# A change to a kernel

A Trainium2 kernel in Tile. Each change is traced through the code before it is run; then its result is given, and at the end why.

## The inputs

From the reference program:

~~~python
D_MODEL = 1024
BATCH = 1
SEQ = 512
DEPTH = 2
N_MIXERS = 2
N_SSD = (DEPTH + 1) // 2
N_GMLP = DEPTH // 2
SSD_EXPAND = 2
SSD_INNER = SSD_EXPAND * D_MODEL
SSD_HEADDIM = 64
SSD_HEADS = SSD_INNER // SSD_HEADDIM
SSD_GROUPS = 8
SSD_STATE = 128
SSD_CONV_DIM = SSD_INNER + 2 * SSD_GROUPS * SSD_STATE
SSD_IN_DIM = 2 * SSD_INNER + 2 * SSD_GROUPS * SSD_STATE + SSD_HEADS
CONV_K = 4
CHUNK = 128
DT_MIN = 0.001
DT_MAX = 0.1
GMLP_INNER = 2 * D_MODEL
GMLP_GROUPS = 16
GMLP_GROUP_DIM = GMLP_INNER // GMLP_GROUPS
GMLP_CHUNK = 128
FFN_DIM = int(math.ceil((8 * D_MODEL / 3) / 256) * 256)
PLE_DIM = 256
RMS_EPS = 1e-6
LN_EPS = 1e-5
kernel_name = 'hybrid_ssd_gmlp_trunk'
_first_inputs = setup_inputs
_narrow_inputs = setup_inputs
~~~

The reference program's inputs, by name, type and shape:

~~~text
x: float32 [1, 512, 1024]
p: float32 [2, 1, 512, 256]
norm_mix: float32 [2, 1024]
norm_ffn: float32 [2, 1024]
ssd_w_in: float32 [1, 1024, 6176]
ssd_conv_w: float32 [1, 4, 4096]
ssd_conv_b: float32 [1, 4096]
ssd_dt_bias: float32 [1, 32]
ssd_a_log: float32 [1, 32]
ssd_d: float32 [1, 32]
ssd_norm_w: float32 [1, 2048]
ssd_w_out: float32 [1, 2048, 1024]
gmlp_w_in: float32 [1, 1024, 4096]
gmlp_b_in: float32 [1, 4096]
gmlp_ln_w: float32 [1, 2048]
gmlp_ln_b: float32 [1, 2048]
gmlp_w_s: float32 [1, 16, 128, 128]
gmlp_b_s: float32 [1, 16, 128]
gmlp_w_out: float32 [1, 2048, 1024]
ffn_w_gate: float32 [2, 1024, 2816]
ffn_w_up: float32 [2, 1024, 2816]
ffn_w_down: float32 [2, 2816, 1024]
ple_w_proj: float32 [2, 256, 1024]
ple_norm: float32 [2, 1024]
ple_gate_norm: float32 [2, 1024]
ple_w_gate: float32 [2, 1024, 1024]
final_norm: float32 [1024]
~~~

## The kernel

This version passes the check below. Parts that the changes do not touch are left out, as marked.

~~~python
from contextlib import ExitStack
import concourse.bass as bass
import concourse.tile as tile
from concourse import mybir
from concourse.masks import make_identity
from concourse._compat import with_exitstack
F32 = mybir.dt.float32
F32R = mybir.dt.float32r
AF = mybir.ActivationFunctionType
# ... lines 10 to 15 stand in the diff
NCH = 4
SI = 2048
RMS_EPS = 1e-6
LN_EPS = 1e-5
PRI = 400
# ... lines 21 to 63 stand in the diff
def trunk(ctx: ExitStack, tc: tile.TileContext, x, p, norm_mix, norm_ffn, ssd_w_in, ssd_conv_w,
          ssd_conv_b, ssd_dt_bias, ssd_a_log, ssd_d, ssd_norm_w, ssd_w_out, gmlp_w_in, gmlp_b_in,
          gmlp_ln_w, gmlp_ln_b, gmlp_w_s, gmlp_b_s, gmlp_w_out, ffn_w_gate, ffn_w_up, ffn_w_down,
          ple_w_proj, ple_norm, ple_gate_norm, ple_w_gate, final_norm, out):
    nc = tc.nc
    act = nc.scalar.activation
    tt = nc.vector.tensor_tensor
    stt = nc.vector.scalar_tensor_tensor
# ... lines 72 to 78 stand in the diff
    names = iter(range(10**6))
    BUFS = {"zs": 4, "acc": 2, "xsT": 4, "BT": 1, "CT": 2, "Btok": 1, "xdt": 2, "xdd": 1,
            "prev": 1, "x3": 1, "csb": 4, "cbm": 1, "u": 2, "sq": 2, "rs": 2}
    def work(tag, dt=F32):
        return wk.tile([P, S], dt, tag=tag, name=f"{tag}_{next(names)}", bufs=BUFS[tag])
    def slot(tag, dt=F32):
        return hp.tile([P, S], dt, tag=tag, name=f"{tag}_{next(names)}")
    sets = ["x", "g"]
    def xslot(k):
        return slot(f"{sets[0]}h{k}", F32R), slot(f"{sets[0]}l{k}", F32R)
    def gslot(k):
# ... lines 90 to 153 stand in the diff
    make_identity(nc, ident)
    ones = cp.tile([P, P], F32, name="ones")
    nc.vector.memset(ones, 1.0)
    ones_r = cp.tile([P, P], F32R, name="ones_r")
    nc.vector.tensor_copy(ones_r, ones)
    U = cp.tile([P, P], F32, name="U")
    nc.gpsimd.memset(U, 1.0)
    nc.gpsimd.affine_select(out=U, in_=U, pattern=[[1, P]], compare_op=ALU.is_ge, fill=0.0, base=0, channel_multiplier=-1)
    Lm = work("x3")[:, :P]
# ... lines 163 to 166 left out
    eps5 = cp.tile([P, 1], F32, name="eps5")
    nc.vector.memset(eps5, LN_EPS)
    rowN, rowA, rowB, rowC = work("csb")[:, :P], work("Btok")[:, :P], work("cbm")[:, :P], work("prev")[:, :P]
    nc.scalar.dma_start(out=rowN[:16], in_=norm_mix.rearrange("i (b q) -> (i b) q", q=P))
    p_tok = [None, None]
    def load_p(i, t, q):
        for j in range(2):
            q.dma_start(
                out=t[j].rearrange("q (c d) -> q c d", d=256),
# ... lines 176 to 187 stand in the diff
    for dst, src in (((16, 32), norm_ffn.rearrange("i (b q) -> (i b) q", q=P)),
                     ((32, 64), ssd_conv_b[0].rearrange("(b q) -> b q", q=P)),
                     ((64, 80), ssd_norm_w[0].rearrange("(b q) -> b q", q=P)),
                     ((80, 96), ple_norm.rearrange("i (b q) -> (i b) q", q=P)),
                     ((112, 128), ple_gate_norm.rearrange("i (b q) -> (i b) q", q=P))):
        q.dma_start(out=rowB[dst[0] : dst[1]], in_=src)
    d2 = cp.tile([P, 2], F32, name="d2")
    q.dma_start(out=d2[96:112], in_=ssd_d[0].rearrange("(b h) -> b h", h=2))
    nc.vector.tensor_copy(rowB[96:112].rearrange("b (h e) -> b h e", e=64),
                          d2[96:112].unsqueeze(2).to_broadcast([16, 2, 64]))
    wdt = work("u")[:, : KD * 32].rearrange("p (k n) -> p k n", n=32)
    q.dma_start(out=wdt, in_=w_in0v[:, :, 6144:6176])
    dtb = cp.tile([P, 32], F32, name="dtb")
    q.dma_start(out=dtb, in_=ssd_dt_bias.partition_broadcast(P).rearrange("q o h -> q (o h)"))
    for dst, src in (((0, 8), final_norm.rearrange("(b q) -> b q", q=P)),
# ... lines 203 to 205 left out
        q.dma_start(out=rowC[dst[0] : dst[1]], in_=src)
    def tr(ps, src):
        nc.tensor.transpose(ps, src, ident)
    pcols = cp.tile([P, 4, P], F32, name="pcols")
    def mm3(ps, wh, wl, xh, xl, start, stop):
        mm(ps, wh, xh, start=start, stop=False)
        mm(ps, wh, xl, start=False, stop=False)
        mm(ps, wl, xh, start=False, stop=stop)
    def split(src, hi, lo):
        act(hi, src, AF.Copy)
        tt(lo, src, f32(hi), op=ALU.subtract)
    def stat(accum, eps, tag="BT"):
        hi, lo = work(tag, F32R), work("rs", F32R)
        split(accum, hi, lo)
        ps = bank()
        mm(ps, ones_r, lo, start=True, stop=False)
        mm(ps, ones_r, hi, start=False, stop=True)
        rs = work("rs")
        act(rs, ps, AF.Sqrt, bias=eps)
        nc.vector.reciprocal(rs, rs)
        return rs
    def rstd_tok(accum, eps=eps6):
        t = wk.tile([P, NCH, 2], F32, tag="rt", name=f"rt_{next(names)}", bufs=4)
        ps = bank()
        for c in range(NCH):
            mm(ps[:, 2 * c : 2 * c + 2], accum[:, c * P : (c + 1) * P], ones[:, :2], start=True, stop=True)
# ... lines 232 to 235 left out
    def on_rows(t, copy=nc.scalar.copy):
        ps = bank()
        for c in range(NCH):
            tr(ps[:, c * P : (c + 1) * P], t[:, c, 0:1].to_broadcast([P, P]))
        rs = work("rs")
        copy(rs, ps)
        return rs
    def embed_p(i, spare):
        for kb in range(2):
            ps = bank()
# ... lines 246 to 253 stand in the diff
            m = len(E)
            ps = bank()
            for k, (ph, pl) in enumerate(spare):
# ... lines 257 to 271 stand in the diff
        for m in range(KD):
            stt(E[m], E[m], pcol(80 + m), rs, op0=ALU.mult, op1=ALU.mult)
    def sq_accum(src, accum, k, scale=1.0 / 32):
        sq = work("sq")
        act(sq, src, AF.Square, scale=scale)
        if accum is None:
            return sq
        nc.gpsimd.tensor_tensor(sq, sq, accum, op=ALU.add)
        return sq
    def pcol(n):
        return pcols[:, 1, n : n + 1]
    def pcolC(n):
        return pcols[:, 2, n : n + 1]
    def pcolN(n):
        return pcols[:, 3, n : n + 1]
    def to_columns(j, rows, n):
        ps = bank()
        nc.tensor.transpose(ps[:, :n], rows[:n], ident[:n, :n])
        nc.vector.tensor_copy(pcols[:, j, :n], ps[:, :n])
    H = [None] * KD
    Xh, Xl = [None] * KD, [None] * KD
# ... lines 293 to 296 left out
    E, spare = [], [[slot(f"gl{2 * j + n}", F32R) for n in range(2)] for j in (1, 2)]
    embed_p(0, spare)
    for c in range(NCH):
        one = slice(c, c + 1)
        stt(slot("gl6"), x_tok[c][0], 1.0 / DM, x_tok[c][0], op0=ALU.mult, op1=ALU.mult, accum_out=ss2[:, c, 0:1])
    ple_products(spare, E)
    for c in range(NCH):
        one = slice(c, c + 1)
        act(slot("gl7"), x_tok[c][1], AF.Square, scale=1.0 / 32, accum_out=ss2[:, c, 1:2])
        tt(ss[:, one], ss2[:, c, 0:1], ss2[:, c, 1:2], op=ALU.add)
    for k in range(KD):
        ps = bank()
        for c in range(NCH):
            tr(ps[:, c * P : (c + 1) * P], x_tok[c][k // 4][:, (k % 4) * P : (k % 4 + 1) * P])
        H[k] = slot(f"h{k}")
        act(H[k], ps, AF.Copy)
# ... lines 313 to 315 left out
    rs = on_rows(rtok, nc.vector.tensor_copy)
    ple_products(spare, E)
    for k in range(KD):
        t = slot(f"gl{6 + k % 2}") if k % 4 < 2 else work("acc")
        stt(t, H[k], pcolN(k), rs, op0=ALU.mult, op1=ALU.mult)
        Xh[k], Xl[k] = xslot(k)
        act(Xh[k], t, AF.Copy)
        (nc.gpsimd if k in (3, 5, 7) else nc.vector).tensor_tensor(Xl[k], t, f32(Xh[k]), op=ALU.subtract)
    class Norm:
        def __init__(self, col, swap=False):
            self.col, self.accum, self.tok, self.rs = col, None, None, None
            if swap:
                nonlocal Xh, Xl
                Xh, Xl = [None] * KD, [None] * KD
                sets.reverse()
        def block(self, k):
            w = self.col(k)
            Xh[k], Xl[k] = xslot(k)
            act(Xh[k], H[k], AF.Identity, scale=w)
            stt(Xl[k], H[k], w, f32(Xh[k]), op0=ALU.mult, op1=ALU.subtract)
            self.accum = sq_accum(H[k], self.accum, k)
        def rstd(self):
            if self.rs is None:
                self.rs = stat(self.accum, eps6)
            return self.rs
    def gemm(n, KB, hi, lo, evac, outer=0, tick=None, ahead=None):
        m = 0
        while m < n:
            cnt = outer if m == 0 and outer > 1 else 1
            us = W.get(cnt, ahead)
            pss = [bank() for _ in range(cnt)]
            for k in range(KB):
                if tick is not None and k % (KB // 2 // cnt) == 0:
                    tick()
                for (wh, wl), ps in zip(us, pss):
                    mm3(ps, wh[:, k], wl[:, k], hi[k], lo[k], k == 0, k == KB - 1)
            for ps in pss:
                evac(m, ps)
                m += 1
    def conv_silu(b, ps, dst):
        a = work("acc")
        act(a, ps, AF.Identity, scale=pcols[:, 0, 96 + b : 97 + b], bias=pcol(32 + b))
# ... lines 358 to 361 left out
    GH, GL = [None] * KD, [None] * KD
# ... lines 363 to 387 left out
    def ssd(g):
        d = grp.pop(g)
        BT, CT, xsT, zs = d["B"], d["C"], d["xs"], d["zs"]
# ... lines 391 to 405 left out
        def y(c):
# ... lines 407 to 409 left out
            for b in range(2):
                o = slice(b * 256 + cc * P, b * 256 + (cc + 1) * P)
                for h2 in range(2):
                    hh = 2 * b + h2
                    half, l, f = slice(h2 * 64, (h2 + 1) * 64), slice(hh * P, (hh + 1) * P), slice(hh * 64, (hh + 1) * 64)
# ... lines 415 to 418 left out
        def tail(c2):
            cols = slice(c2 * 256, (c2 + 1) * 256)
# ... lines 421 to 431 left out
        ps = bank()
        for c in range(NCH):
            mm(ps[:, sl[c]], BT[:, sl[c]], CT[:, sl[c]], start=True, stop=True)
        cbm = work("cbm")
        tt(cbm.rearrange("q (c l) -> q c l", l=P), ps.rearrange("q (c l) -> q c l", l=P),
           U.unsqueeze(1).to_broadcast([P, NCH, P]), op=ALU.mult)
        ps = bank()
        for c in range(NCH):
            tr(ps[:, sl[c]], BT[:, sl[c]])
        Btok = work("Btok")
        act(Btok, ps, AF.Copy)
        xdt = []
        for c2 in range(2):
            ps = bank()
            for cc in range(2):
                for b in range(2):
                    tr(ps[:, cc * 256 + b * P : cc * 256 + (b + 1) * P], xsT[b][:, sl[2 * c2 + cc]])
            t = work("xdt")
            tt(v4(t), v4(ps), hb(dt, g, 2 * c2, 2 * c2 + 2), op=ALU.mult)
            xdt.append(t)
        x01, p01, x3 = work("xdd"), work("prev"), work("x3")
        nc.gpsimd.tensor_tensor(v4(x01), v4(xdt[0]), hb(dec, g, 0, 2), op=ALU.mult)
        nc.gpsimd.tensor_tensor(v3(x3[:, :256]), v3(xdt[1][:, :256]), hc(dec, g, 2), op=ALU.mult)
        xdd = [x01[:, :256], x01[:, 256:], x3[:, :256]]
        prev = [p01[:, :256], p01[:, 256:], x3[:, 256:]]
        for c in range(NCH):
            tt(heads(lm[c]), heads(lm[c]), cbm[:, sl[c]].unsqueeze(1).to_broadcast([P, 4, P]), op=ALU.mult)
            if c:
                nc.gpsimd.tensor_tensor(heads(cte[c]), heads(cte[c]), CT[:, sl[c]].unsqueeze(1).to_broadcast([P, 4, P]), op=ALU.mult)
        yield 3
        pst = [bank(), bank()]
        for c in range(3):
            mm(pst[c // 2][:, (c % 2) * 256 : (c % 2 + 1) * 256], Btok[:, sl[c]], xdd[c], start=True, stop=True)
        nc.vector.tensor_copy(prev[0], pst[0][:, :256])
        for c in (1, 2):
            nc.gpsimd.tensor_tensor(v3(prev[c]), v3(prev[c - 1]), hc(cd, g, c), op=ALU.mult)
            tt(prev[c], prev[c], pst[c // 2][:, (c % 2) * 256 : (c % 2 + 1) * 256], op=ALU.add)
        yield 2
# ... lines 470 to 472 left out
        yield 2
# ... lines 474 to 476 left out
        accum = sq_accum(us[1], sq_accum(us[0], None, 0, scale=1.0 / 16), 1, scale=1.0 / 16)
        yield 6
        rs = stat(accum, eps5, "sq")
        for b in range(2):
            k = 2 * (g % 4) + b
            GH[k], GL[k] = gslot(k)
            stt(us[b], us[b], pcol(64 + 2 * g + b), rs, op0=ALU.mult, op1=ALU.mult)
            split(us[b], GH[k], GL[k])
    def add_h(m, ps):
        tt(H[m], H[m], ps, op=ALU.add)
# ... lines 487 to 493 left out
    gemm(2, KD, Xh, Xl, first_bc, outer=2, ahead=0)
    alog = work("Btok")[:, :32]
    q.dma_start(out=alog, in_=ssd_a_log.partition_broadcast(P).rearrange("q o h -> q (o h)"))
    dtT = work("csb")
    ps = bank()
    for k in range(2):
        for n, x_ in enumerate((Xh, Xl)):
            for j in range(4):
                mm(ps[j * 32 : (j + 1) * 32], wdt[:, 2 * j + k], f32(x_[2 * j + k]), start=k + n == 0, stop=k + n == 2)
    nc.vector.tensor_copy(dtT, ps)
    gemm(1, KD, Xh, Xl, xs)
    ps_dt = bank()
    for c in range(NCH):
        tr(ps_dt[:, c * P : (c + 1) * P], dtT[:, c * P : (c + 1) * P])
    def ct(name):
# ... lines 509 to 515 stand in the diff
        tt(v, v, quarters[:, :, j], op=ALU.add)
    act(s_, v, AF.Abs)
    act(e_, s_, AF.Exp, scale=-1.0)
    nc.vector.tensor_scalar_add(s_, e_, 2.0)
    nc.vector.reciprocal(s_, s_)
    tt(s_, s_, e_, op=ALU.mult)
    tt(s2, s_, s_, op=ALU.mult)
    nc.vector.tensor_scalar_mul(dt, s2, 2.0 / 17)
    for n in (15, 13, 11, 9, 7, 5, 3, 1):
        stt(dt, dt, 2.0 / n, s_ if n == 1 else s2, op0=ALU.add, op1=ALU.mult)
    stt(dt, v, 0.0, dt, op0=ALU.max, op1=ALU.add)
    act(alog, alog, AF.Exp)
    stt(da, dt, -1.0, alog.unsqueeze(1).to_broadcast([P, NCH, 32]), op0=ALU.mult, op1=ALU.mult)
    cs, ecs, dec, cd = ct("cs"), ct("ecs"), ct("dec"), ct("cd")
    cs_dram = ctx.enter_context(tc.tile_pool(name="dr", bufs=1, space=bass.MemoryType.DRAM)).tile([2, NCH, 32, P], F32, name="cs_dram")
    def decays():
        ps = bank()
        flat = [t.rearrange("q c h -> q (c h)") for t in (da, cs, ecs, dec, cd)]
        for j, mat in enumerate((U, Lm, ones)):
            mm(ps[:, j * P : (j + 1) * P], mat, flat[0], start=True, stop=True)
# ... lines 536 to 538 left out
    def spread():
        for j, t in enumerate((cs, ecs)):
            ps = bank()
            for c in range(NCH):
                nc.tensor.transpose(ps[:32, c * P : (c + 1) * P], t[:, c], ident)
            csT = work("csb")
            nc.vector.tensor_copy(csT[:32], ps[:32])
            nc.sync.dma_start(out=cs_dram[j].rearrange("c h l -> h c l"), in_=csT[:32].rearrange("h (c l) -> h c l", l=P))
    gemm(1, KD, Xh, Xl, lambda m, ps: xs(1, ps))
    gemm(1, KD, Xh, Xl, lambda m, ps: z(0, ps))
    gemm(1, KD, Xh, Xl, lambda m, ps: z(1, ps))
    decays()
    running = []
    def tick():
        for r in list(running):
            r[0] -= 1
            if r[0] == 0:
                r[0] = next(r[1], None)
                if r[0] is None:
# ... lines 558 to 560 left out
    def tock():
        for g in list(grp):
            if 12 * g + begin.get(g, 10) == now[0]:
                running.append([1, ssd(g)])
        now[0] += 1
        tick()
    now[0] = 12
    for g in range(1, 8):
        bc, xs, z = in_proj(g)
        for b, evac in enumerate((bc, bc, xs, xs, z, z)):
            gemm(1, KD, Xh, Xl, lambda m, ps: evac(b % 2, ps), tick=tock)
            if g == 1 and b == 0:
                spread()
            if g == 5 and b == 1:
                gemm(8, 8, GH, GL, add_h)
    gemm(8, 6, GH, GL, add_h, outer=2, tick=tick)
    while running:
        tick()
    nf = Norm(lambda k: pcol(16 + k))
    for m2 in range(2):
        (wh, wl), = W.get()
        pss = [bank() for _ in range(4)]
        for mi, ps in enumerate(pss):
            sl = slice(mi * P, (mi + 1) * P)
            for k in range(2):
                mm3(ps, wh[:, k, sl], wl[:, k, sl], GH[6 + k], GL[6 + k], k == 0, k == 1)
# ... lines 587 to 597 stand in the diff
                    a = work("acc")
                    tt(a, ps, rs, op=ALU.mult)
                    s = work("zs")
# ... lines 601 to 619 stand in the diff
            tt(a, ps, norm.rstd(), op=ALU.mult)
            s = work("zs")
            act(s, a, AF.Sigmoid)
            nc.gpsimd.tensor_tensor(s, s, E[m], op=ALU.mult)
            tt(H[m], H[m], s, op=ALU.add)
# ... lines 625 to 641 stand in the diff
                tr(ps[:, gg * P : (gg + 1) * P], ws_raw[j][:, gg * P : (gg + 1) * P])
            tt(wsT[j].rearrange("s (g t) -> s g t", t=P), ps.rearrange("s (g t) -> s g t", t=P),
               U.unsqueeze(1).to_broadcast([P, 4, P]), op=ALU.mult)
        yield
        for j in range(4):
            ps = bank()
            mm(ps, ones, wsT[j], start=True, stop=True)
# ... lines 649 to 659 stand in the diff
    V = [[None] * 4 for _ in range(NCH)]
    stats = cp.tile([P, NCH, 4, 6], F32, name="stats")
    mv = cp.tile([P, NCH, 2], F32, name="mv")
    for n in range(4):
        pss = [bank() for _ in range(NCH)]
        for kk in range(4):
            (wh, wl), = W.get()
            if n == 0 and kk == 3:
                nm1.tok = rstd_tok(nm1.accum)
            for k2 in range(2):
                k = 2 * kk + k2
                for c in range(NCH):
                    sl = slice(c * P, (c + 1) * P)
                    mm3(pss[c], Xh[k][:, sl], Xl[k][:, sl], wh[:, k2], wl[:, k2], k == 0, k == KD - 1)
        rs = nm1.rstd()
        for c in range(NCH):
            t = work("acc")
            stt(t, pss[c], nm1.tok[:, c, 0:1], binb[n], op0=ALU.mult, op1=ALU.add)
            V[c][n] = slot(f"e{4 * n + c}") if n < 2 else work("zs" if n == 2 else "xsT")
# ... lines 679 to 685 left out
    for n in range(4):
        for c in range(NCH):
            nc.vector.tensor_scalar(V[c][n], V[c][n], mv[:, c, 0:1], sd[:, c : c + 1], op0=ALU.subtract, op1=ALU.mult)
    nf1 = Norm(lambda k: pcol(24 + k))
    for half in range(2):
        us = []
        def on_u(m, ps):
            a = work("acc")
            tt(a, ps, rs, op=ALU.mult)
            us.append(work("u"))
            act(us[-1], a, AF.Gelu, bias=pcolC(8 + half * 8 + m))
            if m:
                mix(m - 1)
        def mix(m):
            g = half * 8 + m
            j, gg = g // 4, g % 4
            uu = us[m]
            pm = bank()
            for c in range(NCH):
                mm(pm[:, c * P : (c + 1) * P], V[c][j][:, gg * P : (gg + 1) * P], wsT[j][:, gg * P : (gg + 1) * P], start=True, stop=True)
            mx = work("BT" if m % 2 else "CT")
            stt(mx.rearrange("d (c t) -> d c t", t=P), pm.rearrange("d (c t) -> d c t", t=P), pcolC(24 + g),
                bsb[j][:, gg * P : (gg + 1) * P].unsqueeze(1).to_broadcast([P, NCH, P]), op0=ALU.mult, op1=ALU.add)
            nc.gpsimd.tensor_tensor(mx, mx, uu, op=ALU.mult)
            GH[m], GL[m] = gslot(m)
            split(mx, GH[m], GL[m])
        gemm(8, KD, Xh, Xl, on_u)
        mix(7)
        def on_out(m, ps):
            add_h(m, ps)
# ... lines 716 to 727 stand in the diff
    def rms_tok(dst, n, c0=0, c1=NCH):
        tt(dst[:, c0:c1], sums[:, n, c0:c1, 0], sums[:, n, c0:c1, 1], op=ALU.add)
        act(dst[:, c0:c1], dst[:, c0:c1], AF.Sqrt, bias=eps6)
        nc.vector.reciprocal(dst[:, c0:c1], dst[:, c0:c1])
    def embed_tok():
        (ph, pl) = zip(*spare)
        for nt in range(2):
            (wh, wl), = W.get()
            for c in range(NCH):
                sl = slice(c * P, (c + 1) * P)
                ps = bank()
                for k in range(2):
                    mm3(ps, ph[k][:, sl], pl[k][:, sl], wh[:, k], wl[:, k], k == 0, k == 1)
                nc.vector.tensor_copy(E[c][nt], ps)
                act(work("sq"), ps, AF.Square, scale=1.0 / 32, accum_out=sums[:, 0, c, nt : nt + 1])
    def embed_finish():
        rms_tok(rte, 0)
        for c in range(NCH):
# ... lines 746 to 757 stand in the diff
        embed_finish()
        yield
    ffn(nf1, npg1.block, embed())
    h_tok = [[slot(f"xh{2 * c + nt}") for nt in range(2)] for c in range(NCH)]
    def transpose_h(nt):
        for c in range(NCH):
            ps = bank()
            for kk in range(4):
                tr(ps[:, kk * P : (kk + 1) * P], H[4 * nt + kk][:, c * P : (c + 1) * P])
            act(h_tok[c][nt], ps, AF.Copy)
    def on_gate_tok(c, nt, ps, o, n, last):
        g = work("zs")[:, :n]
        act(g, ps[:, o : o + n], AF.Sigmoid, scale=rtok2[:, c, 0:1])
        if last:
            act(rte[:, :1], g[:, :1], AF.Sqrt)
        ge = work("xsT")[:, :n]
        h = h_tok[c][nt][:, o : o + n]
        tt(ge, g, E[c][nt][:, o : o + n], op=ALU.mult)
        tt(h, h, ge, op=ALU.add)
        dst = sums[:, 1, c, nt : nt + 1]
        if nt and (c == 2 or last):
            stt(work("sq")[:, :n], h, 1.0 / DM, h, op0=ALU.mult, op1=ALU.mult, accum_out=dst)
        else:
            act(work("sq")[:, :n], h, AF.Square, scale=1.0 / 32, accum_out=dst)
        nc.gpsimd.tensor_tensor(h, h, wf[nt][:, o : o + n], op=ALU.mult)
    def norm_out(c0, c1):
        rms_tok(rtf, 1, c0, c1)
        for c in range(c0, c1):
            for n in range(2):
                o = slot(f"xl{2 * c + n}")
                if n and c == 3:
                    act(o, h_tok[c][n], AF.Identity, scale=rtf[:, c : c + 1])
                else:
                    nc.vector.tensor_scalar_mul(o, h_tok[c][n], rtf[:, c : c + 1])
                nc.sync.dma_start(out=out[0, c * P : (c + 1) * P, n * S : (n + 1) * S], in_=o)
    for nt in range(2):
        parts = [(c, 0, S) for c in range(NCH)]
        if nt:
            parts[-1:] = [(NCH - 1, 0, 256), (NCH - 1, 256, 256)]
        pss = [bank() for _ in parts]
        def products(i, kk, wh, wl):
            c, o, n = parts[i]
            sl, cols = slice(c * P, (c + 1) * P), slice(o, o + n)
            for k2 in range(2):
                k = 2 * kk + k2
                mm3(pss[i][:, cols], Xh[k][:, sl], Xl[k][:, sl], wh[:, k2, cols], wl[:, k2, cols], k == 0, k == KD - 1)
        first = 1 if nt else 4
        for kk in range(first):
            (wh, wl), = W.get()
            for i in range(len(parts)):
                products(i, kk, wh, wl)
        if nt == 0:
            rtok2 = rstd_tok(npg1.accum)
            transpose_h(0)
            transpose_h(1)
        us = W.get(4 - first) if nt else []
        for i, (c, o, n) in enumerate(parts):
            for kk, (wh, wl) in enumerate(us, first):
                products(i, kk, wh, wl)
            on_gate_tok(c, nt, pss[i], o, n, o > 0)
            if nt and c == 1:
                norm_out(0, 2)
            if nt and c == 3 and o == 0:
                s3 = sums[:, 1, 3]
                tt(s3[:, 0:1], s3[:, 0:1], s3[:, 1:2], op=ALU.add)
    norm_out(2, 3)
    norm_out(3, 4)
_INS = ['x', 'p', 'norm_mix', 'norm_ffn', 'ssd_w_in', 'ssd_conv_w', 'ssd_conv_b', 'ssd_dt_bias',
        'ssd_a_log', 'ssd_d', 'ssd_norm_w', 'ssd_w_out', 'gmlp_w_in', 'gmlp_b_in', 'gmlp_ln_w',
        'gmlp_ln_b', 'gmlp_w_s', 'gmlp_b_s', 'gmlp_w_out', 'ffn_w_gate', 'ffn_w_up', 'ffn_w_down',
        'ple_w_proj', 'ple_norm', 'ple_gate_norm', 'ple_w_gate', 'final_norm']
_OUTS = [((1, 512, 1024), 'float32')]
def kernel(**inputs):
# ... lines 831 to 837 left out
    for name in _INS:
        a = _np.ascontiguousarray(inputs[name])
        arrays[f"in_{name}_dram"] = a
        args.append(nc.dram_tensor(f"in_{name}_dram", a.shape, _mybir.dt.from_np(a.dtype), kind="ExternalInput").ap())
    for i, (shape, dtype) in enumerate(_OUTS):
        dt = _mybir.dt.from_np(_np.dtype(dtype))
        args.append(nc.dram_tensor(f"out_{i}_dram", shape, dt, kind="ExternalOutput").ap())
# ... lines 845 to 849 left out
~~~

## The check

Each version is built for the chip and then run in the instruction-level simulator with its race detector on. The run must end, and the outputs must be finite and agree with the reference within bounds. A version can fail by a data race, a semaphore race, a deadlock, NaN or inf, wrong values, a read of memory that it has not written, or a refusal by the build. The simulator fills memory that was never written with NaN and refuses most reads of bytes that still belong to an earlier tile. Tile gives a tile its slot at its first write; tiles of one tag take their slots in the order in which the code first writes them, while other ready work may be reordered; a deadlock over slots is found when the kernel is built.

## Change 1, to the kernel above

~~~diff
--- before.py
+++ after.py
@@ -10,6 +10,7 @@
 ALU = mybir.AluOpType
 P = 128
 S = 512
+HS = 256
 DM = 1024
 KD = DM // P
 FF = 2816
@@ -21,43 +22,70 @@
 def f32(ap):
     return ap.bitcast(F32)
 class Weights:
-    def __init__(self, tc, raw_pool, hl_pool, ahead=2):
-        self.tc, self.nc, self.raw_pool, self.hl_pool, self.ahead = tc, tc.nc, raw_pool, hl_pool, ahead
-        self.raws, self.units = [], []
+    def __init__(self, tc, raw_pool, hl_pool, sum_tile):
+        self.tc, self.nc, self.raw_pool, self.hl_pool, self.sum_tile = tc, tc.nc, raw_pool, hl_pool, sum_tile
+        self.raws, self.units, self.at = [], [], []
         self.loaded = self.split = self.taken = 0
-        self.tiles = {}
-    def add(self, dmas, views):
-        r = len(self.raws)
-        self.raws.append([dmas, None])
-        for v in views:
-            self.units.append((r, v))
+        self.tiles, self.sums, self.pair = {}, {}, None
+    def raw(self, dst, src):
+        self.raws.append([dst, src, None])
+        return len(self.raws) - 1
+    def unit(self, r, view, half=None):
+        n = self.at[-1] // 2 if self.at else -1
+        self.at.append(2 * n + 1 if half == 1 else 2 * n + 2)
+        self.units.append((r, view))
+    def add(self, dst, src):
+        self.unit(self.raw(dst, src), dst)
     def _load(self, r):
         while self.loaded <= min(r, len(self.raws) - 1):
-            raw = self.raw_pool.tile([P, 2048], F32, tag="wraw", name=f"wraw{self.loaded}")
-            for dst, src in self.raws[self.loaded][0]:
-                self.nc.sync.dma_start(out=dst(raw), in_=src)
-            self.raws[self.loaded][1] = raw
+            raw = self.raw_pool.tile([P, 1024], F32, tag="wraw", name=f"wraw{self.loaded}")
+            dst, src, _ = self.raws[self.loaded]
+            self.nc.sync.dma_start(out=dst(raw), in_=src)
+            self.raws[self.loaded][2] = raw
             self.loaded += 1
+    def quarter(self, r, t):
+        return self.raws[r][2].rearrange("p (k t n) -> p k t n", t=2, n=P)[:, :, t]
+    def source(self, r, view):
+        if not isinstance(view, str):
+            return view(self.raws[r][2])
+        if view[0] == "A":
+            return self.quarter(r, int(view[2]) - 1)
+        if (r, view) not in self.sums:
+            a11, a12, a21, a22 = (self.quarter(r + i, t) for i in range(2) for t in range(2))
+            s = {v: self.sum_tile(j).rearrange("p (k n) -> p k n", n=P) for j, v in enumerate(("S1", "S2", "S3", "S4"))}
+            tt = self.nc.vector.tensor_tensor
+            tt(s["S1"], a21, a22, op=ALU.add)
+            tt(s["S2"], s["S1"], a11, op=ALU.subtract)
+            tt(s["S3"], a11, a21, op=ALU.subtract)
+            tt(s["S4"], a12, s["S2"], op=ALU.subtract)
+            self.sums |= {(r, v): t for v, t in s.items()}
+        return self.sums.pop((r, view))
     def _split(self, i):
         nc = self.nc
         while self.split <= min(i, len(self.units) - 1):
             n = self.split
             r, view = self.units[n]
-            self._load(r + 1)
-            src = view(self.raws[r][1])
+            self._load(r + 3)
+            src = self.source(r, view)
             a, b = src.shape[1], src.shape[2]
-            hi = self.hl_pool.tile([P, 1024], F32R, tag="whi", name=f"whi{n}")
-            lo = self.hl_pool.tile([P, 1024], F32R, tag="wlo", name=f"wlo{n}")
-            hi = hi[:, : a * b].rearrange("p (a b) -> p a b", b=b)
-            lo = lo[:, : a * b].rearrange("p (a b) -> p a b", b=b)
+            if self.at[n] % 2 == 0:
+                self.pair = [self.hl_pool.tile([P, 1024], F32R, tag=t, name=f"{t}{n}") for t in ("whi", "wlo")]
+            o = self.at[n] % 2 * 512
+            hi, lo = (t[:, o : o + a * b].rearrange("p (a b) -> p a b", b=b) for t in self.pair)
             nc.scalar.activation(hi, src, AF.Copy)
             (nc.gpsimd if n in (2, 3) else nc.vector).tensor_tensor(lo, src, f32(hi), op=ALU.subtract)
             self.tiles[n] = (hi, lo)
             self.split += 1
     def get(self, n=1, ahead=None):
         i = self.taken
+        if ahead is None:
+            last = i
+            while last + 1 < len(self.units) and self.at[last + 1] // 2 <= self.at[i] // 2 + max(n, 2):
+                last += 1
+        else:
+            last = i + n - 1 + ahead
         with self.tc.high_priority(offset=min(PRI, 50 * i)):
-            self._split(i + max(n, self.ahead) if ahead is None else i + n - 1 + ahead)
+            self._split(last)
         self.taken += n
         return [self.tiles.pop(i + j) for j in range(n)]
 @with_exitstack
@@ -72,7 +100,7 @@
     mm = nc.tensor.matmul
     cp = ctx.enter_context(tc.tile_pool(name="cp", bufs=1))
     hp = ctx.enter_context(tc.tile_pool(name="hp", bufs=1))
-    raw_pool = ctx.enter_context(tc.tile_pool(name="wr", bufs=2))
+    raw_pool = ctx.enter_context(tc.tile_pool(name="wr", bufs=5))
     hl_pool = ctx.enter_context(tc.tile_pool(name="wh", bufs=3))
     wk = ctx.enter_context(tc.tile_pool(name="wk", bufs=1))
     psp = ctx.enter_context(tc.tile_pool(name="psp", bufs=8, space=bass.MemoryType.PSUM))
@@ -90,64 +118,67 @@
         return slot(f"{sets[1]}h{k}", F32R), slot(f"{sets[1]}l{k}", F32R)
     def bank():
         return psp.tile([P, S], F32, tag="ps", name=f"ps_{next(names)}")
-    W = Weights(tc, raw_pool, hl_pool)
-    def add_cols(src, col, kb, cols, units=None):
-        v = src.rearrange("(k p) n -> p k n", p=P)
-        W.add([(lambda t, kb=kb, cols=cols: t[:, : kb * cols].rearrange("p (k n) -> p k n", n=cols),
-                v[:, :, col : col + cols])],
-              [lambda t, kb=kb, cols=cols, m=m: t[:, : kb * cols].rearrange("p (k n) -> p k n", n=cols)
-               [:, :, m * P : (m + 1) * P] for m in range(cols // P)])
-    def add_proj(i):
-        v = ple_w_proj[i].rearrange("(k p) n -> p k n", p=P)
-        W.add([(lambda t: t.rearrange("p (k n) -> p k n", n=DM), v)],
-              [lambda t, m=m: t.rearrange("p (k n) -> p k n", n=DM)[:, :, m * S : (m + 1) * S] for m in range(2)])
-    def add_rows(src, row, kb):
-        v = src[row * P : (row + kb) * P].rearrange("(k p) n -> p k n", p=P)
-        W.add([(lambda t: t.rearrange("p (k n) -> p k n", n=DM), v)],
-              [lambda t, m=m: t.rearrange("p (k n) -> p k n", n=DM)[:, :, m * S : (m + 1) * S] for m in range(2)])
+    W = Weights(tc, raw_pool, hl_pool, lambda j: slot(f"e{4 + j}"))
+    def cols_of(kb):
+        return lambda t: t[:, : kb * P].rearrange("p (k n) -> p k n", n=P)
+    def halves_of(t):
+        return t.rearrange("p (k n) -> p k n", n=S)
+    def rows(src):
+        return src.rearrange("(k p) n -> p k n", p=P)
+    def add_cols(src, col, kb, n):
+        for m in range(n):
+            W.add(cols_of(kb), rows(src)[:, :, col + m * P : col + (m + 1) * P])
+    def add_rows(src, row):
+        for m in range(2):
+            W.add(halves_of, rows(src[row * P : (row + 2) * P])[:, :, m * S : (m + 1) * S])
     def add_halves(src, col, n):
         for j in range(n):
-            for h2 in range(2):
-                v = src[h2 * S : (h2 + 1) * S, col + j * S : col + (j + 1) * S]
-                W.add([(lambda t: t.rearrange("p (k n) -> p k n", n=S), v.rearrange("(k p) n -> p k n", p=P))],
-                      [lambda t, m=m: t.rearrange("p (k n) -> p k n", n=S)[:, 2 * m : 2 * m + 2] for m in range(2)])
+            for h in range(4):
+                W.add(halves_of, rows(src[h * 256 : (h + 1) * 256, col + j * S : col + (j + 1) * S]))
     w_in0 = ssd_w_in[0]
     w_in0v = w_in0.rearrange("(k p) n -> p k n", p=P)
+    def add_mixed(gate, up, col):
+        a1, a2, g0, g1 = (W.raw(cols_of(KD), rows(w)[:, :, c : c + P]) for w in (up, gate) for c in (col, col + P))
+        half = lambda h: lambda t: cols_of(KD)(t)[:, 4 * h : 4 * h + 4]
+        W.unit(a1, "A11", 0)
+        W.unit(a1, "A12", 1)
+        W.unit(g0, cols_of(KD))
+        W.unit(a1, "S2", 0)
+        W.unit(a1, "S3", 1)
+        W.unit(g1, half(0), 0)
+        W.unit(a1, "S1", 1)
+        W.unit(g1, half(1), 0)
+        W.unit(a2, "A22", 1)
+        W.unit(a1, "S4", 0)
     def add_ffn(i):
         for part in FFN_PARTS:
             for j in range(part[0], part[1], 2):
-                if i and j == 8:
-                    add_proj(1)
-                add_cols(ffn_w_gate[i], j * P, KD, 256)
-                add_cols(ffn_w_up[i], j * P, KD, 256)
-            kb = part[1] - part[0]
+                if j == 0:
+                    add_cols(ffn_w_gate[i], 0, KD, 2)
+                    add_cols(ffn_w_up[i], 0, KD, 2)
+                else:
+                    add_mixed(ffn_w_gate[i], ffn_w_up[i], j * P)
             for m in range(4):
-                add_cols(ffn_w_down[i][part[0] * P : part[1] * P], m * 256, kb, 256)
+                if i and part[1] == 22 and m == 2:
+                    add_rows(ple_w_proj[1], 0)
+                add_cols(ffn_w_down[i][part[0] * P : part[1] * P], m * 256, part[1] - part[0], 2)
     FFN_PARTS = ((0, 8), (8, 16), (16, 22))
-    def add_group(g):
-        W.add([(lambda t: t.rearrange("p (k n) -> p k n", n=256)[:, :, :P], w_in0v[:, :, 4096 + g * P : 4096 + (g + 1) * P]),
-               (lambda t: t.rearrange("p (k n) -> p k n", n=256)[:, :, P:], w_in0v[:, :, 5120 + g * P : 5120 + (g + 1) * P])],
-              [lambda t, m=m: t.rearrange("p (k n) -> p k n", n=256)[:, :, m * P : (m + 1) * P] for m in range(2)])
+    add_rows(ple_w_proj[0], 0)
+    for g in range(8):
+        add_cols(w_in0, 4096 + g * P, KD, 1)
+        add_cols(w_in0, 5120 + g * P, KD, 1)
         if g == 5:
-            for m in range(4):
-                add_cols(ssd_w_out[0][0:1024], m * 256, 8, 256)
-        add_cols(w_in0, 2048 + g * 256, KD, 256)
-        add_cols(w_in0, g * 256, KD, 256)
-    add_proj(0)
-    for g in range(8):
-        add_group(g)
-    for m in range(4):
-        add_cols(ssd_w_out[0][1024:1792], m * 256, 6, 256)
-    add_rows(ssd_w_out[0], 14, 2)
+            add_cols(ssd_w_out[0][0:1024], 0, 8, 8)
+        add_cols(w_in0, 2048 + g * 256, KD, 2)
+        add_cols(w_in0, g * 256, KD, 2)
+    add_cols(ssd_w_out[0][1024:1792], 0, 6, 8)
+    add_rows(ssd_w_out[0], 14)
     add_ffn(0)
-    for m in range(4):
-        add_cols(ple_w_gate[0], m * 256, KD, 256)
+    add_cols(ple_w_gate[0], 0, KD, 8)
     add_halves(gmlp_w_in[0], 2048, 4)
     for half in range(2):
-        for j in range(4):
-            add_cols(gmlp_w_in[0], half * 1024 + j * 256, KD, 256)
-        for m in range(4):
-            add_cols(gmlp_w_out[0][half * 1024 : (half + 1) * 1024], m * 256, 8, 256)
+        add_cols(gmlp_w_in[0], half * 1024, KD, 8)
+        add_cols(gmlp_w_out[0][half * 1024 : (half + 1) * 1024], 0, 8, 8)
     add_ffn(1)
     add_halves(ple_w_gate[1], 0, 2)
     ident = cp.tile([P, P], F32, name="ident")
@@ -176,12 +207,12 @@
                 in_=p[i, 0, j * 256 : (j + 1) * 256].rearrange("(c q) d -> q c d", q=P))
         p_tok[i] = t
     load_p(0, [slot("gl0"), slot("gl1")], nc.scalar)
-    W._load(0)
+    W._load(1)
     x_tok = [[slot(f"gh{2 * c + n}") for n in range(2)] for c in range(NCH)]
     for n in range(2):
         for c in range(NCH):
             nc.sync.dma_start(out=x_tok[c][n], in_=x[0, c * P : (c + 1) * P, n * S : (n + 1) * S])
-    W._load(1)
+    W._load(2)
     q = nc.sync
     q.dma_start(out=rowA, in_=ssd_conv_w[0].rearrange("j (b q) -> (j b) q", q=P))
     nc.vector.memset(rowB[:32], 0.0)
@@ -246,8 +277,7 @@
             for c in range(NCH):
                 tr(ps[:, c * P : (c + 1) * P], p_tok[i][c // 2][:, (c % 2) * 256 + kb * P : (c % 2) * 256 + (kb + 1) * P])
             split(ps, *spare[kb])
-    away = (1, 2, 3)
-    e_dram = ctx.enter_context(tc.tile_pool(name="de", bufs=1, space=bass.MemoryType.DRAM)).tile([len(away), P, S], F32, name="e_dram")
+    e_dram = ctx.enter_context(tc.tile_pool(name="de", bufs=1, space=bass.MemoryType.DRAM)).tile([KD, P, S], F32, name="e_dram")
     def ple_products(spare, E):
         (wh, wl), = W.get(ahead=0)
         for mi in range(4):
@@ -257,15 +287,17 @@
                 mm3(ps, wh[:, k, mi * P : (mi + 1) * P], wl[:, k, mi * P : (mi + 1) * P], ph, pl, k == 0, k == 1)
             E.append(slot(f"e{m}"))
             nc.vector.tensor_copy(E[m], ps)
-            if m in away:
-                nc.gpsimd.dma_start(out=e_dram[away.index(m)], in_=E[m])
+            nc.gpsimd.dma_start(out=e_dram[m], in_=E[m])
     def ple_finish(E):
-        for n, m in enumerate(away):
+        for m in range(KD):
             E[m] = slot(f"e{m}")
-            nc.gpsimd.dma_start(out=E[m], in_=e_dram[n])
+            nc.gpsimd.dma_start(out=E[m], in_=e_dram[m])
+        yield
         accum = None
-        for m in (0, 4, 5, 6, 7, 1, 2, 3):
+        for m in range(KD):
             accum = sq_accum(E[m], accum, m)
+            if m == 3:
+                yield
         yield
         rs = stat(accum, eps6)
         yield
@@ -509,7 +541,7 @@
         return cp.tile([P, NCH, 32], F32, name=name)
     tmp = work("xdd").rearrange("q (n c h) -> q n c h", c=NCH, h=32)
     v, e_, s_, s2 = (tmp[:, n] for n in range(4))
-    dt, da = ct("dt"), ct("da")
+    dt, da = ct("dt"), work("xdt")[:, :P].rearrange("q (c h) -> q c h", h=32)
     quarters = ps_dt.rearrange("q (c j h) -> q c j h", j=4, h=32)
     tt(v, quarters[:, :, 0], dtb.unsqueeze(1).to_broadcast([P, NCH, 32]), op=ALU.add)
     for j in range(1, 4):
@@ -587,11 +619,38 @@
         for mi, ps in enumerate(pss):
             add_h(4 * m2 + mi, ps)
             nf.block(4 * m2 + mi)
-    def ffn(norm, after, early):
+    lo_, hi_ = slice(0, HS), slice(HS, S)
+    class Quarters:
+        def __init__(self, norm):
+            self.norm, self.right = norm, {n: [] for n in ("B11", "B21", "B22", "T1", "T2", "T3", "T4")}
+            self.places = iter(("CT", "CT", "xdt", "xdt", "xdd", "prev", "x3", "csb", "csb", "csb", "csb", "Btok", "e0", "e1", "e2", "e3"))
+        def place(self):
+            tag = next(self.places)
+            return slot(tag, F32R) if tag[0] == "e" else work(tag, F32R)
+        def steps(self):
+            for k2 in range(4):
+                a, b = 2 * k2, 2 * k2 + 1
+                for name, k, cols in (("B11", a, lo_), ("B21", b, lo_), ("B22", b, hi_)):
+                    self.right[name].append((Xh[k][:, cols], Xl[k][:, cols]))
+                xa, xb, t14, t23 = work("xsT"), work("xsT"), work("u"), work("u")
+                act(xa, H[a], AF.Identity, scale=self.norm.col(a))
+                act(xb, H[b], AF.Identity, scale=self.norm.col(b))
+                tt(t14[:, lo_], xa[:, hi_], xa[:, lo_], op=ALU.subtract)
+                tt(t23[:, lo_], xb[:, hi_], t14[:, lo_], op=ALU.subtract)
+                tt(t23[:, hi_], xb[:, hi_], xa[:, hi_], op=ALU.subtract)
+                tt(t14[:, hi_], xb[:, lo_], t23[:, lo_], op=ALU.subtract)
+                yield
+                for t, names in ((t14, ("T1", "T4")), (t23, ("T2", "T3"))):
+                    hl = self.place(), self.place()
+                    split(t, *hl)
+                    for name, cols in zip(names, (lo_, hi_)):
+                        self.right[name].append([x[:, cols] for x in hl])
+                yield
+    def ffn(norm, after, late):
+        quarters = Quarters(norm)
+        right = quarters.right
         for pi, (b0, b1) in enumerate(FFN_PARTS):
             for j in range(b0, b1, 2):
-                if norm.rs is not None:
-                    next(early, None)
                 gate = [None, None]
                 def on_gate(m, ps):
                     rs = norm.rstd()
@@ -601,19 +660,65 @@
                     act(s, a, AF.Silu)
                     nc.gpsimd.tensor_tensor(s, s, rs, op=ALU.mult)
                     gate[m] = s
+                def put(m, t):
+                    k = j - b0 + m
+                    GH[k], GL[k] = gslot(k)
+                    split(t, GH[k], GL[k])
                 def on_up(m, ps):
-                    k = j - b0 + m
                     t = work("xsT")
                     tt(t, ps, gate[m], op=ALU.mult)
-                    GH[k], GL[k] = gslot(k)
-                    split(t, GH[k], GL[k])
-                gemm(2, KD, Xh, Xl, on_gate, outer=2 if j == 0 else 0)
-                gemm(2, KD, Xh, Xl, on_up)
+                    put(m, t)
+                if j == 0:
+                    gemm(2, KD, Xh, Xl, on_gate, outer=2)
+                    steps = quarters.steps()
+                    gemm(2, KD, Xh, Xl, on_up, tick=lambda: [next(steps, None) for _ in range(2)])
+                    assert next(steps, None) is None
+                    continue
+                a, b, g0, g1 = (bank() for _ in range(4))
+                begun = set()
+                def product(dst, ps, name):
+                    (wh, wl), = W.get()
+                    for k in range(4):
+                        xh, xl = right[name][k]
+                        for w, x in ((wh, xh), (wh, xl), (wl, xh)):
+                            mm(dst, w[:, k], x, start=ps not in begun, stop=k == 3 and w is wl, skip_group_check=True)
+                            begun.add(ps)
+                def plain(ps, k0, k1):
+                    (wh, wl), = W.get()
+                    for k in range(k0, k1):
+                        mm3(ps, wh[:, k - k0], wl[:, k - k0], Xh[k], Xl[k], k == 0, k == KD - 1)
+                t0, t1, u = work("xsT"), work("xsT"), work("u")
+                product(a[:, lo_], "a", "B11")
+                act(t0[:, lo_], a[:, lo_], AF.Copy)
+                product(a[:, hi_], "a", "B21")
+                tt(t0[:, lo_], t0[:, lo_], a[:, hi_], op=ALU.add)
+                plain(g0, 0, KD)
+                on_gate(0, g0)
+                product(a[:, lo_], "a", "T2")
+                act(u[:, lo_], a[:, lo_], AF.Copy)
+                product(b[:, lo_], "b", "T3")
+                act(u[:, hi_], b[:, lo_], AF.Copy)
+                plain(g1, 0, 4)
+                product(a[:, lo_], "a", "T1")
+                tt(t1[:, hi_], a[:, lo_], u[:, hi_], op=ALU.add)
+                plain(g1, 4, KD)
+                on_gate(1, g1)
+                product(b[:, lo_], "b", "T4")
+                tt(t1[:, lo_], u[:, lo_], b[:, lo_], op=ALU.add)
+                product(a[:, lo_], "a", "B22")
+                tt(t1, t1, gate[1], op=ALU.mult)
+                put(1, t1)
+                tt(t0[:, lo_], t0[:, lo_], gate[0][:, lo_], op=ALU.mult)
+                tt(t0[:, hi_], a[:, lo_], gate[0][:, hi_], op=ALU.mult)
+                put(0, t0)
             def on_down(m, ps, last=pi == 2):
                 add_h(m, ps)
                 if last:
                     after(m)
+                    next(late, None)
             gemm(8, b1 - b0, GH, GL, on_down, outer=2)
+        for _ in late:
+            pass
     def ple_gate(norm, xh, xl, E, after):
         def on(m, ps):
             a = work("acc")
@@ -625,17 +730,16 @@
             after(m)
         gemm(8, KD, xh, xl, on, outer=2)
     npg = Norm(lambda k: pcol(112 + k))
-    ws_raw = [work("xdt"), work("xdt"), work("xdd"), work("x3")]
-    bsb = [work("prev"), work("CT"), work("csb"), work("csb")]
-    wsT = [work("csb"), work("csb"), work("cbm"), work("Btok")]
-    binb = []
-    for j in range(4):
-        nc.gpsimd.dma_start(out=ws_raw[j].rearrange("t (g s) -> t g s", s=P), in_=gmlp_w_s[0, 4 * j : 4 * j + 4].rearrange("g t s -> t g s"))
-        nc.gpsimd.dma_start(out=bsb[j].rearrange("q (g t) -> q g t", t=P),
-                            in_=gmlp_b_s[0, 4 * j : 4 * j + 4].partition_broadcast(P))
+    ws_raw, bsb, wsT, binb = [], [], [], []
     def spatial():
+        for j in range(4):
+            ws_raw.append(work(("xdt", "xdt", "xdd", "x3")[j]))
+            bsb.append(work(("prev", "CT", "csb", "csb")[j]))
+            nc.gpsimd.dma_start(out=ws_raw[j].rearrange("t (g s) -> t g s", s=P), in_=gmlp_w_s[0, 4 * j : 4 * j + 4].rearrange("g t s -> t g s"))
+            nc.gpsimd.dma_start(out=bsb[j].rearrange("q (g t) -> q g t", t=P),
+                                in_=gmlp_b_s[0, 4 * j : 4 * j + 4].partition_broadcast(P))
+        wsT.extend(work(t) for t in ("csb", "csb", "cbm", "Btok"))
         yield from ple_finish(E)
-        yield
         for j in range(4):
             ps = bank()
             for gg in range(4):
@@ -649,11 +753,12 @@
             for gg in range(4):
                 sl = slice(gg * P, (gg + 1) * P)
                 stt(bsb[j][:, sl], ps[:, sl], pcolC(40 + 4 * j + gg), bsb[j][:, sl], op0=ALU.mult, op1=ALU.add)
+        yield
         for j, tag in enumerate(("xdt", "xdt", "xdd", "x3")):
             binb.append(work(tag))
             nc.gpsimd.dma_start(out=binb[j], in_=gmlp_b_in[0, 2048 + j * S : 2048 + (j + 1) * S].partition_broadcast(P))
         yield
-    ffn(nf, npg.block, early=spatial())
+    ffn(nf, npg.block, spatial())
     xh, xl = Xh, Xl
     nm1 = Norm(lambda k: pcolN(8 + k), swap=True)
     ple_gate(npg, xh, xl, E, nm1.block)
@@ -716,12 +821,7 @@
             if half:
                 nf1.block(m)
         gemm(8, 8, GH, GL, on_out, outer=2)
-    we = [work("prev"), work("xdd")]
-    wf = [work("csb"), work("csb")]
-    for nt in range(2):
-        nc.gpsimd.dma_start(out=we[nt], in_=ple_norm[1, nt * S : (nt + 1) * S].partition_broadcast(P))
-        nc.gpsimd.dma_start(out=wf[nt], in_=final_norm[nt * S : (nt + 1) * S].partition_broadcast(P))
-    E = [[slot(f"e{2 * c + nt}") for nt in range(2)] for c in range(NCH)]
+    we, wf, E, spare = [], [], [], []
     sums = cp.tile([P, 2, NCH, 3], F32, name="sums")
     rte = cp.tile([P, NCH], F32, name="rte")
     rtf = cp.tile([P, NCH], F32, name="rtf")
@@ -746,12 +846,18 @@
             for nt in range(2):
                 stt(E[c][nt], E[c][nt], rte[:, c : c + 1], we[nt], op0=ALU.mult, op1=ALU.mult)
     npg1 = Norm(lambda k: pcol(120 + k))
-    spare = [(work("csb", F32R), work("xdt", F32R)) for _ in range(2)]
     def embed():
         load_p(1, [work("cbm"), work("Btok")], nc.gpsimd)
+        for nt in range(2):
+            we.append(work(("prev", "xdd")[nt]))
+            wf.append(work("csb"))
+            nc.gpsimd.dma_start(out=we[nt], in_=ple_norm[1, nt * S : (nt + 1) * S].partition_broadcast(P))
+            nc.gpsimd.dma_start(out=wf[nt], in_=final_norm[nt * S : (nt + 1) * S].partition_broadcast(P))
+        E.extend([slot(f"e{2 * c + nt}") for nt in range(2)] for c in range(NCH))
+        spare.extend((work("csb", F32R), work("xdt", F32R)) for _ in range(2))
+        yield
         yield
         embed_p(1, spare)
-        yield
         yield
         embed_tok()
         yield
~~~

### Trace

1. The hunks in diff order:
 - `HS = 256`.
 - `Weights`: raw tiles become [P,1024]; two half-units may share one `whi`/`wlo` pair; four sum tiles; new look-ahead.
 - `wr` goes from 2 to 5 buffers.
 - The weight queue is rebuilt with `add_mixed`; layer 1's projection moves between down columns.
 - Preloads become `_load(1)` and `_load(2)`.
 - `e_dram` holds all eight E tiles; `ple_finish` reloads all eight and yields in new places (tags `e0`-`e7`, `sq`, `BT`, `rs`).
 - `da` moves to tag `xdt`.
 - `Quarters` and a seven-product form of the up matmul (tags `xsT`, `u`, `CT`, `csb`, `e0`-`e3` and others; banks a, b, g0, g1).
 - The side generator now runs as `late`, from `on_down` in the last part.
 - `spatial` and `embed` allocate their tiles inside themselves.

2. Space.
 - `hp` has 48 tags (x, g and h sets, e) of 2048 bytes: 98304.
 - `BUFS` sums to 30 tiles: 61440.
 - `wr` is 5*4096 = 20480, and `wh` is 3*2*4096 = 24576. Together 204800.
 - The Trainium skill gives about 208 KiB usable, leaving about 8,000 bytes.
 - Printed constants: ident, ones, ones_r, U 2048; pcols 2048; dt, cs, ecs, dec, cd 2560; dtb 128; stats 384; some 400 of small tiles and `rt`. That is about 7.6 KB.
 - It fits narrowly. Some constants are on unprinted lines, so a small doubt remains.

3. Does the unit order match its consumer?
 - `add_mixed` queues A11, A12, g0, S2, S3, g1 half 0, S1, g1 half 1, A22, S4.
 - The loop takes B11, B21, `plain(g0)`, T2, T3, `plain(g1,0,4)`, T1, `plain(g1,4,KD)`, T4, B22. They pair one to one.
 - Positions relative to an even start are 0, 1, 2, 4, 5, 6, 7, 8, 9, 10: six pairs, each half-1 unit sharing its predecessor's tile.
 - Layer 1's projection follows four down units. `embed` calls `embed_tok` on its fourth `next`, at m = 3, after exactly four down units have been taken. This matches.

4. Is the algebra right?
 - T1 = B12-B11, T2 = B22-T1, T3 = B22-B12, and `t14[:, hi_]` = B21-T2.
 - Bank a's left half goes P1, P1+S2T2, then +S1T1, then +S4B22. t0's left half is P1+A12B21.
 - t1's right half adds S3T3 to a. t1's left half is u (P1+S2T2) plus b, where b holds S3T3 + A22(B21-T2).
 - These are the four Winograd outputs with their signs correct.

5. Do the written-bits support this?
 - `start=ps not in begun` is true once per key. The first matmul on a clears the bank's bits, so the right half's first matmul overwrites.
 - Later products on the left half accumulate. No second start on a or b clears them; g0 and g1 are separate banks.
 - The Trainium skill's PSUM page states both behaviours and allows a synchronised read in the middle of a group. This holds.

6. Can the raw prefetch lock up?
 - Splitting g0 calls `_load(r + 3)` with r = a1+2, so raw a1+5 waits for one of the five slots, for example a1's. That slot is freed by the sums and the A11/A12 splits.
 - The sums need only a1 and a2, which are already loaded, plus `e4`-`e7`, freed by earlier splits or by the gpsimd stores to `e_dram`.
 - Raw a1+6 waits for another slot: g0's raw frees one at its own split, and a2's raw frees one at A22's split, whose hl pair waits for g0's matmuls. Nothing in the chain sits behind the blocked sync DMA.
 - The hl look-ahead covers the current pair and two more, three buffers. No cycle.

7. The 16 `Quarters` places are 2 CT, 2 xdt, xdd, prev, x3, 4 csb, Btok and e0-e3. `steps` takes four per k2, 16 in all. No tag is asked for more than its buffers, and every right-hand operand's last use precedes `late` in the code.

8. The `sq` tag has `"sq": 2`, and the diff does not change it. `sq_accum` writes a new tile with `act(sq, src, AF.Square, ...)`, then runs `nc.gpsimd.tensor_tensor(sq, sq, accum, op=ALU.add)`. While an accumulation runs, its old and new tiles are both live, so one chain needs both slots. Do two chains ever overlap?

9. The last part of `ffn(nf, npg.block, spatial())` calls, per m, `add_h`, then `after(m)`, then `next(late, None)`.
 - m = 0: `npg.block(0)` writes sq tile s0, and `npg.accum` = s0. `late` step 1 issues the loads, the E reloads included, and stops at `ple_finish`'s first yield.
 - m = 1: `npg.block(1)` writes s1 into the other slot and adds s0. s0 is freed; `npg.accum` = s1. `late` step 2 enters `for m in range(KD)`: E[0] gives s2, in s0's old slot, with `accum` = s2.
 - E[1] now asks for s3. One slot holds s1, the other s2.

10. Who could free either slot?
 - s2 is released after the gpsimd add that computes s3 + s2. That add needs s3's Square first, which needs the slot.
 - s1 is released after its reader in `npg.block(2)`. That add needs its own new `sq` tile, which comes after s3, s4 and s5 in code order, and tiles of one tag are first written in that order.
 - Reordering other ready work cannot help: both releases lie behind s3's first write, and s3's first write lies behind a release. The cycle closes.

11. Did the earlier form avoid this? There the side generator ran inside the gate loop, and `ple_finish` summed all eight squares in one step, before any `npg.block`. `nf.accum` was already consumed, since the call was guarded by `norm.rs is not None`. The new call point and the yield after m == 3 put the two chains side by side.

12. Does layer 1 repeat it? `embed_tok` writes `work("sq")` only as a scratch output beside `accum_out`, so such a tile is released at once. One chain plus scratch fits in two slots. Only layer 0's `ffn` is affected.

13. `da` in `xdt` is [P,128] and its printed reader is `decays`, before the loop over later groups. Two `xdt` slots exist, and no blocking reader is printed.

14. Weighing: the algebra, PSUM bits, unit order and raw prefetch hold as printed. Space is tight but fits on the printed lines. The `sq` tag needs three live tiles from two slots at `late` step 2 of layer 0, on every schedule. The forecast is a deadlock over slots, found when the kernel is built.

Verdict before the run: it deadlocks (chance of passing: 4 in 100).

### Result

The version deadlocked.

~~~text
DeadlockException: Deadlock detected!
Tile xdt_875_7263 (needed by I-7264, InstDMACopy from kernel.py::759) is waiting for a slot of tag 'xdt' of pool 'wk' (bufs=2); all of that tag's slots are held by xdt_812_6959, xdt_814_6963.
Tile x3_878_7269 (needed by I-7270, InstDMACopy from kernel.py::759) is waiting for a slot of tag 'x3' of pool 'wk' (bufs=1); all of that tag's slots are held by x3_818_6971.
Tile xdd_877_7267 (needed by I-7268, InstDMACopy from kernel.py::759) is waiting for a slot of tag 'xdd' of pool 'wk' (bufs=1); all of that tag's slots are held by xdd_816_6967.
Tile sq_836_7005 (needed by I-7006, InstActivation from kernel.py::308) is waiting for a slot of tag 'sq' of pool 'wk' (bufs=2); all of that tag's slots are held by sq_834_7000, sq_835_7003.
Tile whi195_7175 (needed by I-7177, InstActivation from kernel.py::75) is waiting for a slot of tag 'whi' of pool 'wh' (bufs=3); all of that tag's slots are held by whi192_7022, whi193_7067, whi194_7110.
Tile wraw140_7271 (needed by I-7272, InstDMACopy from kernel.py::43) is waiting for a slot of tag 'wraw' of pool 'wr' (bufs=5); all of that tag's slots are held by wraw135_7020, wraw136_7065, wraw137_7108, wraw138_7173, wraw139_7230.
If the tiles on a line above must be live at the same time, raise bufs= for their tag or give some of them another tag.
  line 951, in kernel: with _tile.TileContext(nc) as tc:
~~~

## Trying a fix

Steps 8 to 10 found it: `sq_836_7005` waits while `sq_834_7000` (block 1's sum) and `sq_835_7003` (square of `E[0]`) hold both slots. The chains need separate tags; SBUF is nearly full, and `u`'s two slots are idle in the down loop.

~~~diff
--- before.py
+++ after.py
@@ -296,5 +296,5 @@
         accum = None
         for m in range(KD):
-            accum = sq_accum(E[m], accum, m)
+            accum = sq_accum(E[m], accum, m, tag="u")
             if m == 3:
                 yield
@@ -304,6 +304,6 @@
         for m in range(KD):
             stt(E[m], E[m], pcol(80 + m), rs, op0=ALU.mult, op1=ALU.mult)
-    def sq_accum(src, accum, k, scale=1.0 / 32):
-        sq = work("sq")
+    def sq_accum(src, accum, k, scale=1.0 / 32, tag="sq"):
+        sq = work(tag)
         act(sq, src, AF.Square, scale=scale)
         if accum is None:
~~~

Each chain now has two slots, enough for its old sum and new square. The last earlier `u` tile is read before the down loop, and `on_u` asks for the next one only after `stat` has consumed this sum, so the new tag closes no cycle. No space is added. The risk left is a fault that the deadlock hid: wrong values, a race, or the narrow SBUF total of step 2. Chance of passing: 85 in 100.

The patched version passed the check.

The run confirms that the slot cycle is gone and that the build's space allocation accepts this version; it was not run on a chip. The patch cures the fault and keeps both chains side by side, giving up no overlap that the code shows. "The chains need separate tags" is too strong: finishing the E sum before `npg.block(0)` would also do, with less overlap. `zs`, idle there too, was another choice. "SBUF is nearly full" rests partly on left-out lines.

## Why change 1 failed

The deciding rule is the stated check's: tiles of one tag are first written in code order. The slot count comes from `BUFS` in the code.

The passing kernel had the same `sq_accum` lines. There, `ple_finish` added up all eight squares in one step, in the gate loop, before any `npg.block`.

On a chip. The build stops while the instructions are being ordered, so no program exists and nothing reaches a chip.

The trace in hindsight. Steps 8 to 10 decided it, and they hold.

Step 11 is false in "The new call point and the yield after m == 3 put the two chains side by side": the call point alone does it. The request for the third tile comes at E[1], before that yield is reached, and without any yield the sums would still run beside a live `npg.accum`.

Step 6 is incomplete where it says what frees `e4`-`e7`: in layer 1 the first sums wait for `V[c][1]`, which holds those slots until the matmuls of `mix` in half 0 have read it. That reader comes earlier in the code, so no cycle follows.

The other numbers recount: 30 work tiles, 48 `hp` tags, 204800 bytes, 16 places, six pairs.

The patched version keeps the weight queue, seven products, pool sizes and `xdt` place for `da`, so the doubts of steps 2 to 7 and 13 are settled for the check. The space total in step 2 rested partly on left-out lines.

To carry over. When a generator is moved to run between the steps of another running sum, count the live tiles of each shared tag at the point of interleaving: a chain that waits holds its sum, and the chain that runs needs its old sum and its new square, so two such chains on one tag need three slots.
